# A change to a kernel

A Trainium2 kernel in raw Bass. Each change is traced through the code before it is run; then its result is given, and at the end why.

## The inputs

From the reference program:

~~~python
D_MODEL = 1024
BATCH = 1
SEQ = 512
DEPTH = 2
GRID_W = 64
CTX_LEN = 256
N_MIXERS = 3
CHUNK = 64
CONV_K = 3
Q_BLOCK = 128
ROPE_BASE = 10000.0
EPS = 1e-6
ADA_CHUNKS = 6
GDN_HEADS = 8
GDN_HEAD_K = 128
GDN_HEAD_V = 128
GDN_KW = GDN_HEADS * GDN_HEAD_K
GDN_VW = GDN_HEADS * GDN_HEAD_V
GDN_IN = 2 * GDN_KW + 2 * GDN_VW + 4 * GDN_HEADS
SSD_INNER = 2 * D_MODEL
SSD_HEAD_DIM = 64
SSD_HEADS = SSD_INNER // SSD_HEAD_DIM
SSD_GROUPS = 8
SSD_STATE = 128
SSD_GN = SSD_GROUPS * SSD_STATE
SSD_CONV_CH = SSD_INNER + 2 * SSD_GN
SSD_IN = SSD_INNER + SSD_CONV_CH + 2 * SSD_HEADS
MLA_HEADS = 16
MLA_NOPE = 64
MLA_ROPE = 32
MLA_V = 64
MLA_Q_RANK = 768
MLA_KV_RANK = 256
MLA_IN = MLA_Q_RANK + MLA_KV_RANK + MLA_ROPE
N_EXPERTS = 16
EXPERT_FF = 1024
EC_CAPACITY = 2
F32 = jnp.float32
FOX_HEADS = 8
FOX_HEAD_DIM = 64
FOX_WIDTH = FOX_HEADS * FOX_HEAD_DIM
POOL_WINDOWS = (2, 4, 8, 16)
POOL_GROUPS = len(POOL_WINDOWS)
POOL_WIDTH = D_MODEL - FOX_WIDTH
LRU_WIDTH = D_MODEL
def setup_inputs(seed=0):
    out = dict(first_inputs(seed))
    for name, value in second_inputs(seed + 1).items():
        if name != "x":
            out[name + "_2"] = value
    return out
def setup_inputs(seed=0):
    import zlib
    import numpy as np
    out = dict(_drawn_inputs(seed))
    spreads = {}
    factors = {'gdn_norm_g': 2.979,
     'ssd_conv_b': 3.357,
     'ssd_d': 3.058,
     'od_b_a_2': 58.953,
     'od_b_x_2': 25.003,
     'norm2_g': 2.932}
    for name, (base, spread) in spreads.items():
        noise = np.random.default_rng([zlib.crc32(name.encode()), seed]).standard_normal(out[name].shape)
        drawn = base * np.exp(spread * noise) if base else spread * noise
        out[name] = __import__('jax').numpy.asarray(drawn.astype(out[name].dtype))
    for name, factor in factors.items():
        out[name] = (out[name] * factor).astype(out[name].dtype)
    return out
~~~

## The kernel

This version passes the check below. Parts that the changes do not touch are left out, as marked.

~~~python
from contextlib import ExitStack, contextmanager
import numpy as np
import concourse.bass as bass
from concourse import mybir
F32 = mybir.dt.float32
U32 = mybir.dt.uint32
ALU = mybir.AluOpType
ACT = mybir.ActivationFunctionType
AX = mybir.AxisListType
P = 128
D = 1024
KT = D // P
HALF_K = KT // 2
NX, NC = 512, 256
T = NX + NC
TC, TX = NC // P, NX // P
TT = TC + TX
# ... lines 18 to 23 left out
NE, FF = 16, 1024
# ... lines 25 to 33 left out
TILES = P // GROUP
ORDER = (tuple(range(TT)), tuple(reversed(range(TC))) + tuple(reversed(range(TC, TT))))
class Marks:
    def __init__(self, sem, *names):
        self.sem, self.names = sem, names
# ... lines 39 to 43 left out
    def __init__(self, sem, steps):
        self.sem, self.steps = sem, steps
# ... lines 46 to 48 left out
    def __init__(self, nc, ctx, slots):
        self.slots = slots
        self.buf = ctx.enter_context(nc.sbuf_tensor("weight_ring", [P, slots, SLOT], F32))
        self.extra = None
        self.arrived = [nc.alloc_semaphore(name=f"weights_arrived_{s}") for s in range(2 * slots)]
        self.used = [nc.alloc_semaphore(name=f"weights_used_{s}") for s in range(2 * slots)]
        self.loads, self.index, self.issued = [], {}, 0
        self.slot, self.before, self.times, self.turn = [], [], [], []
        self.last, self.count, self.turns, self.wide, self.next = {}, {}, {}, 0, 0
    def plan(self, name, source, wide=False, slot=None):
# ... lines 59 to 74 left out
        self.last[slot] = n
# ... lines 76 to 81 left out
        slot, sources = self.slot[n], self.loads[n]
        if len(sources) == 1:
            return [self.part(slot, sources[0].shape)]
        _, a, b = sources[0].shape
# ... lines 86 to 89 left out
        sources = self.loads[n]
        if len(sources) == 1:
            return self.parts(n)[0]
        _, a, b = sources[0].shape
# ... lines 94 to 115 left out
    def __init__(self, nc, ctx, dram):
        self.nc, self.ctx, self.dram = nc, ctx, dram
        self.bank = [ctx.enter_context(nc.psum_tensor(f"bank{i}", [P, 512], F32)) for i in range(8)]
        self.stages, self.buffers = 0, 0
    def sb(self, ctx, name, *shape):
        self.buffers += 1
        return ctx.enter_context(self.nc.sbuf_tensor(f"{name}_b{self.buffers}", [P, *shape], F32))
# ... lines 123 to 143 left out
    core.ident = core.sb(ctx, "ident", P)
    core.ones = core.sb(ctx, "ones", P)
    core.tri = core.sb(ctx, "tri", 2, P)
    core.strict = core.sb(ctx, "strict", 2, P)
    core.level = core.sb(ctx, "level", len(LEVELS), P)
    core.iota = core.sb(ctx, "iota", 2 * CAPX)
    core.zero = core.sb(ctx, "zero", 1)
    core.eps = core.sb(ctx, "eps", 1)
    pieces, at = {}, 0
    for name, _ in VECTORS:
# ... lines 154 to 156 left out
    groups = -(-at // P)
    core.cols = core.sb(ctx, "cols", groups * P)
    core.col0 = {name: first for name, (first, _) in pieces.items()}
    width = {n: int(np.prod(dram[n].shape)) for n in HEADED}
    heads = core.sb(ctx, "heads", sum(width.values()))
    core.head, first = {}, 0
    for n in HEADED:
        core.head[n] = heads[:, first:first + width[n]]
        first += width[n]
    core.c2 = core.sb(ctx, "c2", KT, 2)
    copies = []
    for name, (first, n) in pieces.items():
        source, done = flat_rows(dram[name]), 0
# ... lines 170 to 175 left out
        rows = core.sb(own, "vector_rows", groups, P)
# ... lines 177 to 241 left out
def columns(core, name, index=0, count=KT):
    first = core.col0[name] + index * count
    return core.cols[:, first:first + count]
# ... lines 245 to 250 left out
        last = pe.matmul(bank[group, :], core.c32[:, k, :], w[:, k, :], start=(k < TILES), stop=(k >= KT - TILES))
# ... lines 252 to 254 left out
        last = pe.matmul(target[:, 2 * c:2 * c + 2], rows[:, c * P:(c + 1) * P], core.ada_pick[:], start=True, stop=True)
    return last
def ada_bias(core, layer, first, last):
    at = core.col0["ada_b"] + 48 * layer
# ... lines 259 to 268 left out
        rows = core.sb(own, "ada_rows", ADA_FIRST, 512)
# ... lines 270 to 306 left out
class Renorm:
# ... lines 308 to 310 left out
    def __init__(self, core, own, sems, groups, X, ready, bank, junk, xn=None, hT=None, factor=None, shift=None, M=None,
                 gain=None, residual=True, scalar_rows=(0,), free=None):
        names = (self.POST if M else ()) + (self.PRE if hT else ())
        self.sem = dict(zip(names, sems))
        self.core, self.groups, self.X, self.M, self.gain, self.residual = core, groups, X, M, gain, residual
        self.ready, self.bank, self.junk, self.xn, self.hT = ready, bank, junk, xn, hT
        self.factor, self.shift, self.scalar_rows, self.free = factor, shift, scalar_rows, free
        n = sum(len(g) for g in groups)
        self.ss, self.rms, self.inv = (core.sb(own, x, n) for x in ("sum_squares", "rms", "inverse_rms"))
        if M:
            self.post_ss, self.post_rms, self.post_inv = (core.sb(own, x, n) for x in (
                "post_squares", "post_rms", "post_inverse"))
        self.junked = 0
# ... lines 324 to 336 left out
        act.activation(self.junk, source, ACT.Square, accum_out=sums[:, n:n + 1]).then_inc(sem, 1)
# ... lines 338 to 371 left out
    def wait_joined(self, engine, g, q):
        if not self.M:
            self.ready(engine, g, q)
        else:
            engine.wait_ge(self.sem["joined" if self.residual else "gained"], self.first(g) + q + 1)
# ... lines 377 to 407 left out
    def wait_scaled(self, engine, g, q):
        if q in self.scalar_rows:
            engine.wait_ge(self.sem["scaled_on_scalar"], self.on_scalar(g, q))
        else:
            engine.wait_ge(self.sem["scaled_on_vector"], self.on_vector(g, q))
    def turn(self, pe, g, after=None):
# ... lines 414 to 424 left out
    def move_on_scalar(self, act, g):
        for q, n, t in self.rows(g):
            act.wait_ge(self.sem["turned"], 2 * n + 1)
            for k in range(4):
                source, target = self.bank(g, q, 0)[:, k * P:(k + 1) * P], self.hT(t)[:, k, :]
# ... lines 430 to 448 left out
def norm_rows(core, X, groups, sources, hT, factor, shift, xn, last_load, gain_source=None, loaded_before=None):
    names = (Renorm.POST if gain_source is not None else ()) + Renorm.PRE
    G = len(groups)
    with ExitStack() as own, core.stage("gain_loaded", *[f"loaded{g}" for g in range(G)], *names) as (
            block, gain_loaded, *sems):
        loaded, sems = loaded_before or sems[:G], sems[G:]
# ... lines 455 to 461 stand in the diff
        @block.sync
        def _(sp):
            for g in range(G if sources else 0):
                for target, source in sources(g):
                    sp.dma_start(target, source).then_inc(loaded[g], 16)
            if gain is not None:
                sp.dma_start(gain[:], gain_source.partition_broadcast(P)).then_inc(gain_loaded, 16)
# ... lines 469 to 482 left out
                    steps.move_on_scalar(act, g - 1)
            steps.move_on_scalar(act, G - 1)
# ... lines 485 to 493 stand in the diff
                steps.scale_on_vector(dve, g)
                if g:
# ... lines 496 to 505 left out
def conv_project(core, hT, jobs, taps, bias, last_load, side=(), complete=False, skip=None, chain=None):
    nc = core.nc
    with ExitStack() as own, core.stage("projected", "padded", "convolved", "activated", "squared",
# ... lines 509 to 521 left out
        half = T // 2
# ... lines 523 to 686 left out
    def __init__(self, core, own, n, tokens, banks):
        self.core, self.n = core, n
        self.lane = 32 if n <= 32 else 64
        self.tiles = P // self.lane
        self.runs = [(i * (tokens // len(banks)), (i + 1) * (tokens // len(banks))) for i in range(len(banks))]
        self.banks = [core.bank[b] for b in banks]
        self.pad = core.sb(own, "narrow_weight", KT, self.lane)
        self.pick = core.sb(own, "narrow_pick", n)
        self.parts = core.sb(own, "narrow_parts", tokens)
# ... lines 696 to 708 left out
        for (a, b), bank in zip(self.runs, self.banks):
# ... lines 710 to 715 left out
        for r, ((a, b), bank) in enumerate(zip(self.runs, self.banks)):
# ... lines 717 to 725 left out
    def __init__(self, core, ctx, tag, heads):
        self.heads = heads
        self.step = core.sb(ctx, f"{tag}_step", TT, 2, heads)
        self.g = core.sb(ctx, f"{tag}_g", TT, 2, heads)
        self.cum = core.sb(ctx, f"{tag}_cum", TT, 2, heads)
        self.from_start = core.sb(ctx, f"{tag}_from_start", TT, 2, heads)
        self.to_end = core.sb(ctx, f"{tag}_to_end", TT, 2, heads)
        self.whole = core.sb(ctx, f"{tag}_whole", TT, 2, heads)
# ... lines 734 to 736 left out
    def __init__(self, core, own, load, H, bias, a_log, dec, with_beta):
        n = 2 * H
        self.core, self.load, self.H, self.n, self.bias, self.a_log, self.dec = core, load, H, n, bias, a_log, dec
        self.with_beta = with_beta
        self.first = n if with_beta else 0
        width = self.first + n
        self.narrow = Narrow(core, own, width, T, (6, 7))
        self.x, self.ax, self.ex = (core.sb(own, name, TT, n) for name in ("gate_x", "gate_abs", "gate_exp"))
        self.a = core.sb(own, "gate_a", n)
        self.acc = core.bank[4][:, 0:TT * width].rearrange("p (t n) -> p t n", n=width)
        self.sums = core.bank[6][:, 0:TT * n].rearrange("p (t d h) -> p t d h", d=2, h=H)
        self.wholes = core.bank[7][:, 0:TT * n].rearrange("p (t n) -> p t n", n=n)
    def begin(self, sems):
        (self.laid, self.multiplied, self.copied, self.turned, self.on_vector, self.on_scalar, self.summed) = sems
# ... lines 751 to 863 left out
        S = core.sb(own, "d_state", 2, GQ, P)
# ... lines 865 to 1231 left out
def gemm_seven(core, src, groups, tiles, evac, last_load, T, on_scalar=False, tail=None, heads=None):
    nt = len(tiles)
    pairs = nt // 2
    half = pairs * P
# ... lines 1236 to 1241 left out
    with ExitStack() as own, core.stage("token_sums", "weight_sums", "plain", "product", "combined", "first_copied",
                                        "moved", "link", *(tail.names() if tail else ()), *(heads.NAMES if heads else ())) as (
            block, token_sums, weight_sums, plain, product, combined, first_copied, moved, link, *tail_sems):
        S = core.sb(own, "token_block_sums", 3, src.shape[1] // 2, half)
        C = core.sb(own, "product_parts", 2 if on_scalar else 1, 7, HN)
        first = core.sb(own, "first_product", 2, 1, HN)
# ... lines 1248 to 1252 left out
        steps = tail.steps(core, own, tail_sems, row_groups, rows_ready, tail_bank) if tail else None
# ... lines 1254 to 1400 left out
        def _(dve):
# ... lines 1402 to 1429 left out
            def combine(u):
                at = C[:, u % 2 if on_scalar else 0]
# ... lines 1432 to 1445 left out
                dve.tensor_tensor(at[:, 3, :], at[:, 6, :], pair_bank(u, 2)[:, 0, :], ALU.add).then_inc(combined, 1)
# ... lines 1447 to 1449 left out
                dve.tensor_tensor(at[:, 1:3, :], at[:, 5:7, :], pair_bank(u, 3), ALU.add).then_inc(combined, 1)
# ... lines 1451 to 1491 left out
class JoinTail:
    def __init__(self, core, own, X, M, gain_source, hT=None, factor=None, out=None):
        self.core, self.X, self.M, self.gain_source, self.hT = core, X, M, gain_source, hT
        self.factor, self.out = factor, out
        self.gain = core.sb(own, "gain_row", D)
        self.junk = core.sb(own, "squares", D)
    def names(self):
        return ("gain_loaded", "rows_stored") + Renorm.POST + (Renorm.PRE if self.hT is not None else ())
    def steps(self, core, own, sems, groups, ready, bank):
        self.gain_loaded, self.rows_stored, *rest = sems
        hT = self.hT
# ... lines 1503 to 1505 left out
    def load(self, sp):
        sp.dma_start(self.gain[:], self.gain_source.partition_broadcast(P)).then_inc(self.gain_loaded, 16)
    def wait_rows(self, dve):
        pass
    def wait_loaded(self, dve):
        dve.wait_ge(self.gain_loaded, 16)
# ... lines 1512 to 1515 left out
                sp.dma_start(self.out[:, t, :], self.X[:, t, :]).then_inc(self.rows_stored, 16)
    def end(self, sp, groups):
# ... lines 1518 to 1525 stand in the diff
        return self.X[:, t - self.first, :]
    def steps(self, core, own, sems, groups, ready, bank):
        self.rows_loaded, self.normed_stored, *self.rows_stored = sems[:5]
        self.groups = groups
        def free(engine, g, q):
            if self.in_place(g):
                engine.wait_ge(self.rows_stored[g], 32)
        return Renorm(core, own, sems[5:], groups, self.row, ready, bank, self.junk,
# ... lines 1534 to 1539 left out
    def load(self, sp):
        for t in range(self.first, TT):
            sp.dma_start(self.row(t), self.source(t)).then_inc(self.rows_loaded, 16)
    def wait_rows(self, dve):
        dve.wait_ge(self.rows_loaded, 16 * (TT - self.first))
    def store_rows(self, sp, steps, g):
        for q, n, t in steps.rows(g):
            steps.ready(sp, g, q)
            sp.dma_start(self.core.x_dram[t * P:(t + 1) * P, :], self.row(t)).then_inc(self.rows_stored[g], 16)
    def store_normed(self, sp, steps, g):
        for q, n, t in steps.rows(g):
# ... lines 1551 to 1563 stand in the diff
class Heads:
    NAMES = ("gate_spread", "gate_copied", "head_squared", "head_mean", "head_rooted", "head_inverse", "gated",
             "gated_turned", "turned_on_scalar", "turned_on_vector")
    def __init__(self, core, own, y, yT, gate, streams, first):
        self.core, self.y, self.yT, self.gate, self.streams, self.first = core, y, yT, gate, streams, first
        self.z = core.sb(own, "z_part", 4, 512)
        self.evacuated = 0
    def begin(self, own, sems, tiles, cols, moved, combined):
        (self.gate_spread, self.gate_copied, self.squared, self.mean, self.rooted, self.inverse, self.gated,
         self.turned, self.turned_on_scalar, self.turned_on_vector) = sems
        self.tiles, self.cols, self.moved, self.combined = tiles, cols, moved, combined
# ... lines 1575 to 1599 left out
    def turn(self, pe, v, side, banks):
# ... lines 1601 to 1614 left out
class DeltaHeads(Heads):
    def __init__(self, core, own, y, yT, gate):
        super().__init__(core, own, y, yT, gate, 2, 0)
        self.ss = core.sb(own, "head_sums", TT * GH)
        self.rms = core.sb(own, "head_rms", TT * GH)
        self.inv = core.sb(own, "head_inverse", TT * GH)
        self.junk = core.sb(own, "head_squares", GK)
# ... lines 1622 to 1648 left out
    def move_on_scalar(self, act, v, side, banks, rows=(0, 1)):
# ... lines 1650 to 1654 left out
    def move_on_vector(self, dve, v, side, banks, rows=(0, 1)):
# ... lines 1656 to 1666 left out
    def __init__(self, core, own, kept, y, yT, gate):
        super().__init__(core, own, y, yT, gate, 1, TC)
        self.parts = core.sb(own, "row_squares", TX, SI // 512)
        self.rms = core.sb(own, "row_rms", TX)
        self.inv = kept
        self.junk = core.sb(own, "row_junk", 512)
# ... lines 1673 to 1690 left out
    def move_on_scalar(self, act, v, side, banks, rows=(0, 1)):
# ... lines 1692 to 1698 left out
    def move_on_vector(self, dve, v, side, banks, rows=(0, 1)):
# ... lines 1700 to 1722 left out
def add_gated(X, gate, tmp, width=512):
# ... lines 1724 to 1736 left out
def swiglu_up(core, hT, hid, T, loads, last_load):
# ... lines 1738 to 1740 left out
    for g, u, f0, tiles in loads:
        for name, part in ((g, "gate"), (u, "up")):
            units += [(name, part, f0 + c, c, c + 2 == tiles) for c in range(0, tiles, 2)]
    with ExitStack() as own, core.stage("token_sums", "weight_sums", "product", "combined", "activated", "stored",
# ... lines 1745 to 1747 left out
        S = core.sb(own, "swiglu_sums", 2, 4, HK, P)
        C = core.sb(own, "swiglu_parts", 2, 7, HN)
        first = core.sb(own, "swiglu_first", 2, 1, HN)
# ... lines 1751 to 1860 left out
    groups, lead = len(WINDOWS), WINDOWS[-1]
# ... lines 1862 to 1965 left out
    pairs, parts = FH // 2, NX // FD
# ... lines 1967 to 2097 left out
    tiles = LD // P
# ... lines 2099 to 2235 left out
def route(core, hT, sets, layer, rows, row_parts, gates, gate, last_load):
    nt = sum(len(tiles) for tiles, _, _, _ in sets)
    used = sum(cap for _, cap, _, _ in sets)
    groups = used // GROUP
    with ExitStack() as own, core.stage("summed", "dve_done", "exped", "turned", "link", "back", "laid",
# ... lines 2241 to 2258 left out
        runs = [(a, min(a + 4, nt)) for a in range(0, nt, 4)]
# ... lines 2260 to 2292 left out
        def _(dve):
# ... lines 2294 to 2313 left out
            at = 0
            for tiles, cap, first, _ in sets:
                cols = slice(at, at + len(tiles) * P)
                source = affT[0:NE, cols]
                for n in range(cap // 8):
# ... lines 2319 to 2321 left out
                    if n < cap // 8 - 1:
                        target = left[0:NE, n % 2, cols]
                        linked(dve.match_replace(target, best[0:NE, eight], source, -1.0))
                        source = target
# ... lines 2326 to 2351 left out
COLS = D // TILES
# ... lines 2353 to 2359 left out
def expert_order():
    order = []
    for e in range(NE + 1):
        if e < NE:
            order += [(e, part) for part in EXPERT_PARTS[:4]]
# ... lines 2365 to 2371 stand in the diff
    which_of = [which for which, _, cap in parts for _ in range(cap // GROUP)]
    target = core.x_dram.rearrange("t (c n) -> (t c) n", n=COLS)
# ... lines 2374 to 2382 stand in the diff
        sl = core.sb(own, "moe_silu", groups, COLS)
        hid = core.sb(own, "moe_hid", groups, COLS)
        hT = core.sb(own, "moe_hidT", groups, COLS // P, P)
# ... lines 2386 to 2391 stand in the diff
            return core.bank[(6, 7, 3)[g]][:, 0:COLS]
        @block.sync
        def _(sp):
            ring.feed(sp, last_load)
        @block.gpsimd
        def _(pool):
            def fetch(e):
                pool.indirect_dma_start(got[0:slots, e % 2, :], None, core.h_dram,
# ... lines 2400 to 2405 stand in the diff
                    fetch(n + 2)
                if n >= 2:
                    e = n - 2
                    pool.wait_ge(out_made, e + 1)
                    if e:
                        pool.wait_ge(added, 16 * groups * e)
                    for g in range(groups):
                        pool.indirect_dma_start(target, bass.IndirectOffsetOnAxis(row_parts[:, g, e:e + 1], 0),
                                                out[:, e % 2, g, :], None, compute_op=ALU.add).then_inc(added, 16)
            pool.wait_ge(added, 16 * groups * NE)
        @block.tensor
        def _(pe):
            def turn_tokens(e):
                pe.wait_ge(fetched[e % 2], 16 * (e // 2 + 1))
                if e >= 2:
                    pe.wait_ge(hidden_moved, e - 1)
                elif e:
                    pe.wait_ge(tokens_moved, e)
                for k in range(KT):
                    last = pe.transpose(turn[k // HALF_K][:, (k % HALF_K) * slots:(k % HALF_K + 1) * slots],
                                        got[0:slots, e % 2, k * P:(k + 1) * P], core.ident[0:slots, 0:slots])
                last.then_inc(tokens_turned, 1)
            def gate_up(e, n):
                if n == 0:
                    pe.wait_ge(tokens_moved, e + 1)
                    if e:
                        pe.wait_ge(hidden_made, e)
                name = f"moe{layer}_{e}_in{n}"
                ring.wait(pe, name)
                w = ring.view(name)
                for k in range(QUARTER_K):
                    kt = QUARTER_K * n + k
                    for g in range(groups):
                        for c in range(TILES):
                            last = pe.matmul(in_bank(g)[lanes[c], :], xs[:, e % 2, kt, g * GROUP:(g + 1) * GROUP],
                                             w[:, k, :, c * COLS:(c + 1) * COLS], start=(kt == 0),
                                             stop=(kt == KT - 1))
                last.then_inc(ring.used_up(name), 1)
            def turn_hidden(e):
# ... lines 2445 to 2448 left out
                for g in range(groups):
                    for b in range(per):
                        n = g * per + b
                        last = pe.transpose(turn[n // 4][:, (n % 4) * P:(n % 4 + 1) * P],
                                            hid[:, g, b * P:(b + 1) * P], core.ident[:])
                last.then_inc(hidden_turned, 1)
            def down(e):
                pe.wait_ge(hidden_moved, e + 1)
                if e:
                    pe.wait_ge(out_made, e)
                for n in range(2):
                    name = f"moe{layer}_{e}_down{n}"
                    ring.wait(pe, name)
                    w = ring.view(name)
                    for f in range(HALF_K):
                        ft = HALF_K * n + f
                        per = COLS // P
                        for g in range(groups):
                            for c in range(TILES):
                                last = pe.matmul(out_bank(g)[lanes[c], :], hT[:, g, ft % per, lanes[ft // per]],
# ... lines 2469 to 2486 stand in the diff
                ring.done(act, f"moe{layer}_{e}_in3")
                if e:
# ... lines 2489 to 2493 left out
        def _(dve):
            def move_tokens(e):
                dve.wait_ge(tokens_turned, e + 1)
                for k in range(KT):
                    for which, first, cap in parts:
                        here = (k % HALF_K) * slots + first
                        last = dve.tensor_scalar(xs[:, e % 2, k, first:first + cap],
                                                 turn[k // HALF_K][:, here:here + cap],
                                                 core.factor[:, 1, k, which:which + 1],
                                                 core.mod[:, 3 * KT + k, which:which + 1], ALU.mult, ALU.add)
                last.then_inc(tokens_moved, 1)
# ... lines 2505 to 2511 stand in the diff
                    last = dve.scalar_tensor_tensor(out=out[:, e % 2, g, :], in0=out_bank(g),
# ... lines 2513 to 2526 stand in the diff
                    dve.wait_ge(hidden_turned, e)
                for g in range(groups):
# ... lines 2529 to 2534 stand in the diff
                for b, bank in enumerate(turn):
                    some = range(b * 4, min(b * 4 + 4, groups * per))
                    if len(some):
                        last = dve.tensor_copy(
# ... lines 2539 to 2545 stand in the diff
    ACT_FRONT, DVE_FRONT = ["gap", "decay"], ["cbm", "w"]
    with ExitStack() as own, core.stage(
            "pe_front_f", "pe_front_b", "pe_y_f", "pe_y_b", "pe_back_f", "pe_back_b", "act_front_f", "act_front_b",
# ... lines 2549 to 2574 left out
        H = core.sb(own, "s_state", 2, HG, SR, SP_)
        bank = [[core.bank[4 * d + i] for i in range(4)] for d in (FWD, BWD)]
        units = [(s, g) for s in range(TT) for g in range(HG)]
        first = TC * HG
        def wait(engine, marks, u, name):
            engine.wait_ge(marks.sem, marks.at(u, name))
# ... lines 2581 to 2586 left out
        def head(x, d, t, g, r):
            at = SR * (g0 + g) + r
# ... lines 2589 to 2611 left out
        def _(pe):
# ... lines 2613 to 2619 left out
            for n in range(2):
                at = TC * 2 * SH + n * P
                last = pe.transpose(bank[FWD][0][:, n * P:(n + 1) * P], cum[:, at:at + P], core.ident[:])
            last.then_inc(rows_turned, 1)
            for u, (s, g) in enumerate(units):
                f = u - first
                for d in (FWD, BWD):
# ... lines 2627 to 2631 left out
                    pe.transpose(bank[d][1][:, 0:P], BT[:, g, cols], core.ident[:]).then_inc(peb[d].sem, 1)
# ... lines 2633 to 2751 left out
    def columns_of(name, w, count, first=0, width=512):
# ... lines 2753 to 2774 left out
        for layer, j in SIDE_TILES[half][tiles]:
            ring.plan(f"ada{layer}_{j}", by_k(dram["ada_w"][layer], j * 512, (j + 1) * 512), slot=2)
    for half in range(2):
        for n, (part, tiles) in enumerate((("q", slice(0, 1)), ("k", slice(1, 5)), ("v", slice(5, None)))):
# ... lines 2779 to 2814 left out
def tile_cols(t, first=0):
    return slice((t - first) * P, (t - first + 1) * P)
def first_norm(core, own, source, last_load, X=None):
    hT = core.sb(own, "hT", KT, T)
    groups = [[t, t + 1] for t in range(0, TT, 2)]
    with ExitStack() as inner:
        before = core.input_loaded if X is not None else None
        X = core.sb(inner, "X", TT, D) if X is None else X
        xn = core.sb(inner, "xn", TT, D)
# ... lines 2824 to 2832 left out
def gdn_layer(core, kept):
    O = kept.rearrange("p (t h c) -> p t h c", t=TT, h=GH)
    with ExitStack() as own:
        hT = first_norm(core, own, None, f"ada0_{ADA_FIRST - 1}", kept.rearrange("p (t n) -> p t n", t=TT))
        with ExitStack() as scans:
# ... lines 2838 to 2840 left out
            taps, tiles = core.col0["gdn_conv_w"], 3 * GH
# ... lines 2842 to 2859 left out
        gate = core.sb(own, "gate", 2, D)
# ... lines 2861 to 2864 left out
        X = core.sb(own, "X", TT, D)
# ... lines 2866 to 2871 left out
def ssd_layer(core, kept):
    Y = kept.rearrange("p (t h c) -> p t h c", t=TX, h=SH)
    with ExitStack() as own:
        hT = first_norm(core, own, lambda t: core.x_dram[t * P:(t + 1) * P, :], f"moe0_{NE - 1}_down1")
        with ExitStack() as scans:
            dec = Decays(core, scans, "ssd", SH)
            chain = ("ssd_dt", SH, core.head["ssd_dt_bias"], core.head["ssd_a_log"], dec, False)
            taps, tiles = core.col0["ssd_conv_w"], (SI + 2 * SG * SN) // P
# ... lines 2880 to 2903 left out
        inv = core.sb(own, "ssd_inverse", TX)
        gate = core.sb(own, "gate", 1, D)
        yT = core.sb(own, "ssd_yT", SI // P, NX)
        with ExitStack() as sums:
# ... lines 2908 to 2925 stand in the diff
    if nt == TT:
        sets.insert(0, (list(range(TC)), CAPC, CAPX, 0))
        parts.append((1, CAPX, CAPC))
    with ExitStack() as own:
        core.ring.extra = core.sb(own, "weight_ring_extra", core.ring.slots, SLOT)
        rows = own.enter_context(core.nc.sbuf_tensor(f"slot_rows_{layer}", [P, NE], U32))
        groups = sum(cap for _, cap, _, _ in sets) // GROUP
        row_parts = own.enter_context(core.nc.sbuf_tensor(f"slot_row_parts_{layer}", [P, groups, NE], U32))
# ... lines 2934 to 2940 stand in the diff
def swiglu_layer(core, X, M, hT, layer, following):
    with ExitStack() as own:
        hid = core.sb(own, "hidden", DFF // P, NX)
        n = -(-DFF // 512)
        loads = [(f"ffn{layer}_gate{j}", f"ffn{layer}_up{j}", 4 * j, min(4, DFF // P - 4 * j)) for j in range(n)]
        T = M[:].rearrange("p t n -> p (t n)").rearrange("p (i k n) -> p i k n", i=4, n=NX // 2)
# ... lines 2947 to 2952 left out
def even_layer(core, X, M, hT, following):
    with ExitStack() as own:
        catT = core.sb(own, "mixedT", KT, NX)
        with ExitStack() as inner:
            QT = core.sb(inner, "qT", 4, NX)
            KTt = core.sb(inner, "kT", 4, NX)
            U = core.sb(inner, "u", len(WINDOWS), WINDOWS[-1] + NX)
# ... lines 2960 to 2966 left out
def odd_layer(core, X, M, hT, following):
    with ExitStack() as own:
        gate = core.sb(own, "lru_gate", KT, NX)
        raw = core.sb(own, "lru_raw", KT, 3 + NX)
        xr = core.sb(own, "lru_x", KT, NX)
        y = core.sb(own, "lru_y", KT, NX)
        odd_mix(core, hT, raw, xr, gate, y, "od_in1")
# ... lines 2974 to 2988 stand in the diff
        even_layer(core, X, M, hT, normed_by("ffn_pre_g_2", 0))
        swiglu_layer(core, X, M, hT, 0, normed_by("mix_pre_g_2", 1))
        odd_layer(core, X, M, hT, normed_by("ffn_pre_g_2", 1))
        swiglu_layer(core, X, M, hT, 1, {"out": token_major(out[0])})
def program(nc, dram, out):
    with ExitStack() as ctx:
        core = Core(nc, ctx, dram)
        core.ring = Ring(nc, ctx, 3)
        core.x_dram = nc.dram_tensor("residual", (T, D), F32, kind="Internal").ap()
        core.row_dram = nc.dram_tensor("decay_rows", ((TT - TC) * 2 * SH, P), F32, kind="Internal").ap()
# ... lines 2999 to 3002 left out
        with ExitStack() as first_layer:
# ... lines 3004 to 3006 left out
            with ExitStack() as conditioning:
                core.c32 = core.sb(conditioning, "c_padded", KT, GROUP)
                core.ada_pick = core.sb(conditioning, "ada_pick", 2)
                kept = core.sb(conditioning, "heads_out", TT * D)
                core.input_loaded = [nc.alloc_semaphore(name=f"input_rows_loaded_{g}") for g in range(TT // 2)]
                ada(core, kept[:].rearrange("p (t n) -> p t n", t=TT))
                gdn_layer(core, kept[:])
                moe_layer(core, 0, list(range(TT)), kept[:].rearrange("p (k n) -> p k n", k=KT))
        core.mod, core.factor = second
# ... lines 3016 to 3023 stand in the diff
          "ssd_norm_g", "ssd_w_out", "final_norm_g", "mix_pre_g_2", "mix_post_g_2", "ffn_pre_g_2",
          "ffn_post_g_2", "ffn_w_gate_2", "ffn_w_up_2", "ffn_w_down_2", "ev_w_in_2", "ev_b_f_2",
          "ev_pool_w_2", "ev_pool_scale_2", "ev_w_out_2", "od_w_in_2", "od_conv_w_2", "od_conv_b_2",
          "od_w_a_2", "od_b_a_2", "od_w_x_2", "od_b_x_2", "od_lam_2", "od_w_out_2"]
def kernel(**inputs):
# ... lines 3029 to 3032 left out
    for name in INPUTS:
        a = np.ascontiguousarray(inputs[name])
        arrays[f"in_{name}"] = a
        dram[name] = nc.dram_tensor(f"in_{name}", a.shape, F32, kind="ExternalInput").ap()
# ... lines 3037 to 3040 left out
~~~

## The check

Each version is built for the chip and then run in the instruction-level simulator with its race detector on. The run must end, and the outputs must be finite and agree with the reference within bounds. A version can fail by a data race, a semaphore race, a deadlock, NaN or inf, wrong values, a read of memory that it has not written, or a refusal by the build. The simulator fills memory that was never written with NaN and refuses most reads of bytes that still belong to an earlier tile.

## Change 1, to the kernel above

~~~diff
--- before.py
+++ after.py
@@ -455,7 +455,8 @@
         gain = core.sb(own, "gain_row", D) if gain_source is not None else None
         junk = core.sb(own, "squares", D)
         def ready(engine, g, q):
-            engine.wait_ge(loaded[g], 16 * len(groups[g]))
+            if sources or loaded_before:
+                engine.wait_ge(loaded[g], 16 * len(groups[g]))
         steps = Renorm(core, own, sems, groups, X, ready, lambda g, q, i: core.bank[4 * (g % 2) + 2 * q + i], junk[:],
                        xn, hT, factor, shift, X if gain is not None else None,
                        gain[:] if gain is not None else None, residual=False)
@@ -485,9 +486,10 @@
         @block.vector
         def _(dve):
             if gain is not None:
-                dve.wait_ge(gain_loaded, 16)
                 for g in range(G):
                     steps.post_inverse(dve, g)
+                    if g == 0:
+                        dve.wait_ge(gain_loaded, 16)
                     steps.join(dve, g)
             for g in range(G):
                 steps.pre_inverse(dve, g)
@@ -1518,8 +1520,9 @@
         if self.out is not None:
             sp.wait_ge(self.rows_stored, 16 * TX)
 class RouteTail:
-    def __init__(self, core, X, source, first, xn, hT, junk):
+    def __init__(self, core, X, source, first, xn, hT, junk, keep=False):
         self.core, self.X, self.source, self.first, self.xn, self.hT, self.junk = core, X, source, first, xn, hT, junk
+        self.keep = keep
     def names(self):
         return ("rows_loaded", "normed_stored", "rows_stored0", "rows_stored1", "rows_stored2") + Renorm.PRE
     def row(self, t):
@@ -1551,13 +1554,14 @@
             steps.wait_scaled(sp, g, q)
             sp.dma_start(self.core.h_dram[t * P:(t + 1) * P, :], steps.xn(g, q, t)).then_inc(self.normed_stored, 16)
     def store(self, sp, steps, g):
-        self.store_rows(sp, steps, g)
+        if not self.keep:
+            self.store_rows(sp, steps, g)
         if g:
             self.store_normed(sp, steps, g - 1)
         if g == len(steps.groups) - 1:
             self.store_normed(sp, steps, g)
     def end(self, sp, groups):
-        for g in range(groups):
+        for g in range(0 if self.keep else groups):
             sp.wait_ge(self.rows_stored[g], 32)
         sp.wait_ge(self.normed_stored, 32 * groups)
 LAG = 3
@@ -2365,7 +2369,7 @@
         if e:
             order += [(e - 1, part) for part in EXPERT_PARTS[4:]]
     return order
-def moe(core, layer, parts, rows, row_parts, gates, gate, last_load):
+def moe(core, layer, parts, rows, row_parts, gates, gate, last_load, X=None):
     ring = core.ring
     slots = sum(cap for _, _, cap in parts)
     groups = slots // GROUP
@@ -2374,9 +2378,9 @@
     lanes = [slice(c * GROUP, (c + 1) * GROUP) for c in range(TILES)]
     with ExitStack() as own, core.stage("fetched_even", "fetched_odd", "tokens_turned", "tokens_moved", "activated",
                                         "hidden_made", "hidden_turned", "hidden_moved", "out_made", "added",
-                                        "gates_laid") as (
+                                        "gates_laid", "numbered", "floated", "picked", "placed", "summed") as (
             block, fetched_even, fetched_odd, tokens_turned, tokens_moved, activated, hidden_made, hidden_turned,
-            hidden_moved, out_made, added, gates_laid):
+            hidden_moved, out_made, added, gates_laid, numbered, floated, picked, placed, summed):
         fetched = (fetched_even, fetched_odd)
         got = core.sb(own, "moe_tokens", 2, D)
         xs = core.sb(own, "xs", 2, KT, slots)
@@ -2386,6 +2390,12 @@
         out = core.sb(own, "moe_out", 2, groups, COLS)
         og = core.sb(own, "moe_out_gate", 2, COLS)
         turn = (core.bank[4], core.bank[5])
+        if X is not None:
+            token = core.sb(own, "token_row_parts", NX)
+            wanted = core.sb(own, "wanted_row_parts", groups, NE)
+            pick = core.sb(own, "pick", 2, groups, NX)
+        def place_bank(e, t, half):
+            return core.bank[(0 if e == NE - 1 and t % 2 else 2) + half]
         def in_bank(g):
             return core.bank[g]
         def out_bank(g):
@@ -2400,6 +2410,14 @@
                                         bass.IndirectOffsetOnAxis(rows[0:slots, e:e + 1], 0)).then_inc(fetched[e % 2], 16)
             fetch(0)
             fetch(1)
+            if X is not None:
+                for c in range(TILES):
+                    pool.iota(token[lanes[c], :], [[TILES, NX]], base=NC * TILES + c, channel_multiplier=0,
+                              allow_small_or_imprecise_dtypes=True).then_inc(numbered, 1)
+                for e in range(2, NE):
+                    pool.wait_ge(tokens_turned, e - 1)
+                    fetch(e)
+                return
             for n in range(NE + 2):
                 if n + 2 < NE:
                     pool.wait_ge(tokens_turned, n + 1)
@@ -2469,18 +2487,39 @@
                                                  w[:, f, c * COLS:(c + 1) * COLS], start=(ft == 0),
                                                  stop=(ft == KT - 1))
                     last.then_inc(ring.used_up(name), 1)
+            def place_rows(e, t):
+                n = TX * e + t
+                if t == 0:
+                    pe.wait_ge(out_made, e + 1)
+                    pe.wait_ge(picked, e + 1)
+                free = n - 1 if e == NE - 1 and t else n
+                if free:
+                    pe.wait_ge(summed, free)
+                for g in range(groups):
+                    for c in range(TILES):
+                        at = (c % 2) * COLS
+                        last = pe.matmul(place_bank(e, t, c // 2)[:, at:at + COLS],
+                                         pick[lanes[c], e % 2, g, t * P:(t + 1) * P], out[lanes[c], e % 2, g, :],
+                                         start=(g == 0), stop=(g == groups - 1))
+                last.then_inc(placed, 1)
             turn_tokens(0)
             for e in range(NE):
-                gate_up(e, 0)
-                gate_up(e, 1)
-                if e + 1 < NE:
-                    turn_tokens(e + 1)
-                gate_up(e, 2)
-                gate_up(e, 3)
+                for n in range(4):
+                    if X is not None and e >= 2:
+                        place_rows(e - 2, n)
+                    gate_up(e, n)
+                    if n == 1 and e + 1 < NE:
+                        turn_tokens(e + 1)
                 if e:
                     down(e - 1)
                 turn_hidden(e)
+            if X is not None:
+                for t in range(TX):
+                    place_rows(NE - 2, t)
             down(NE - 1)
+            if X is not None:
+                for t in range(TX):
+                    place_rows(NE - 1, t)
         @block.scalar
         def _(act):
             for e in range(NE):
@@ -2505,7 +2544,10 @@
             def store_out(e):
                 ring.done(dve, f"moe{layer}_{e}_down1")
                 if e >= 2:
-                    dve.wait_ge(added, 16 * groups * (e - 1))
+                    if X is None:
+                        dve.wait_ge(added, 16 * groups * (e - 1))
+                    else:
+                        dve.wait_ge(placed, TX * (e - 1))
                 if e == 0:
                     dve.wait_ge(gates_laid, 1)
                 for g in range(groups):
@@ -2513,14 +2555,39 @@
                                                     scalar=gates[:, g, e:e + 1], in1=og[:, which_of[g], :],
                                                     op0=ALU.mult, op1=ALU.mult)
                 last.then_inc(out_made, 1)
+            def pick_tokens(e):
+                if e == 0:
+                    dve.wait_ge(numbered, TILES)
+                    dve.wait_ge(floated, 1)
+                if e >= 2:
+                    dve.wait_ge(placed, TX * (e - 1))
+                for g in range(groups):
+                    last = dve.tensor_scalar(pick[:, e % 2, g, :], token[:], wanted[:, g, e:e + 1], None, ALU.is_equal)
+                last.then_inc(picked, 1)
+            def add_rows(e, t):
+                dve.wait_ge(placed, TX * e + t + 1)
+                if e:
+                    dve.wait_ge(summed, TX * (e - 1) + t + 1)
+                for half in range(2):
+                    x = X[:, t, half * 512:(half + 1) * 512]
+                    last = dve.tensor_tensor(x, x, place_bank(e, t, half)[:], ALU.add)
+                last.then_inc(summed, 1)
+            if X is not None:
+                dve.tensor_copy(wanted[:], row_parts[:]).then_inc(floated, 1)
             for which in sorted(set(which_of)):
                 for c in range(TILES):
                     last = dve.tensor_copy(og[lanes[c], which, :], gate[lanes[c], which, c * COLS:(c + 1) * COLS])
             last.then_inc(gates_laid, 1)
             move_tokens(0)
             for e in range(NE):
+                if X is not None and e >= 2:
+                    add_rows(e - 2, 0)
+                    add_rows(e - 2, 1)
                 if e + 1 < NE:
                     move_tokens(e + 1)
+                if X is not None and e >= 2:
+                    add_rows(e - 2, 2)
+                    add_rows(e - 2, 3)
                 ring.done(dve, f"moe{layer}_{e}_in3")
                 dve.wait_ge(activated, e + 1)
                 if e:
@@ -2529,6 +2596,8 @@
                     last = dve.tensor_tensor(hid[:, g, :], sl[:, g, :], in_bank(g)[:, COLS:2 * COLS], ALU.mult)
                 last.then_inc(hidden_made, 1)
                 if e:
+                    if X is not None:
+                        pick_tokens(e - 1)
                     store_out(e - 1)
                 dve.wait_ge(hidden_turned, e + 1)
                 per = COLS // P
@@ -2539,7 +2608,14 @@
                             hT[:].rearrange("p g b c -> p (g b c)")[:, some[0] * P:(some[-1] + 1) * P],
                             bank[:, 0:len(some) * P])
                 last.then_inc(hidden_moved, 1)
+            if X is not None:
+                for t in range(TX):
+                    add_rows(NE - 2, t)
+                pick_tokens(NE - 1)
             store_out(NE - 1)
+            if X is not None:
+                for t in range(TX):
+                    add_rows(NE - 1, t)
 HG = SG // 2
 def ssd_scan(core, BT, CT, XS, Y, dec, g0, last_load):
     PE_BACK, POOL_BACK, DVE_OUT = ["bturn", "state"], ["te", "fade"], ["within", "scaled", "out"]
@@ -2908,18 +2984,18 @@
             heads = BlockHeads(core, sums, inv[:], kept.rearrange("p (t n) -> p t n", t=TX), yT[:], gate[:])
             gemm_seven(core, hT[:, :, NC:], [[(f"ssd_z{j}", KT)] for j in range(SI // 512)], range(TC, TT),
                        heads.evacuate, "ssd_z3", block_sums(core, sums), on_scalar=True, heads=heads)
-        X = core.sb(own, "X", TX, D)
+        X = kept[:, TX * D:].rearrange("p (t n) -> p t n", t=TX)
+        xn = core.sb(own, "xn", TX, D)
         tmp = core.sb(own, "gated", 512)
         groups = [[(f"ssd_out{j}_{n}", KT) for n in range(SI // D)] for j in range(2)]
-        xn = kept[:, TX * D:].rearrange("p (t n) -> p t n", t=TX)
         squares = hT[:].rearrange("p k n -> p (k n)")[:, 4 * HALF_K * 256:4 * HALF_K * 256 + D]
         tail = RouteTail(core, X, lambda t: core.x_dram[t * P:(t + 1) * P, :], TC, lambda g, q, t: xn[:, t - TC, :],
-                         kept[:, 0:TX * D].rearrange("p (k n) -> p k n", k=KT), squares)
+                         kept[:, 0:TX * D].rearrange("p (k n) -> p k n", k=KT), squares, keep=True)
         gemm_seven(core, yT[:], groups, range(TC, TT), add_scaled(lambda t: X[:, t - TC, :], gate, inv, tmp), "ssd_out1_1",
                    as_block_sums(hT[:]), tail=tail)
 def token_major(x):
     return x.rearrange("(t p) n -> p t n", p=P)
-def moe_layer(core, layer, tiles, hT):
+def moe_layer(core, layer, tiles, hT, X=None):
     nt = len(tiles)
     sets = [(list(range(TC, TT)), CAPX, 0, NC)]
     parts = [(0, 0, CAPX)]
@@ -2934,7 +3010,7 @@
         gates = core.sb(own, "slot_gates", groups, NE)
         gate = core.sb(own, "gate", 2, D)
         route(core, hT, sets, layer, rows, row_parts, gates, gate, f"router{layer}")
-        moe(core, layer, parts, rows, row_parts, gates, gate, f"moe{layer}_{NE - 1}_down1")
+        moe(core, layer, parts, rows, row_parts, gates, gate, f"moe{layer}_{NE - 1}_down1", X)
         core.ring.extra = None
 def copy_parts(M):
     return lambda dve, linked, j, r, t, part: dve.tensor_copy(M[:, t, j * 512:(j + 1) * 512], part)
@@ -2974,15 +3050,12 @@
         tail = JoinTail(core, own, X, M, core.dram["mix_post_g_2"][1], **following)
         gemm_seven(core, y[:], [[(f"od_out{j}", KT)] for j in range(2)], range(TX), copy_parts(M), "od_out1",
                    as_block_sums(hT[:]), tail=tail)
-def second_part(core, out):
+def second_part(core, out, X, hT):
     with ExitStack() as own:
-        X = core.sb(own, "X", TX, D)
         M = core.sb(own, "mixed", TX, D)
-        hT = core.sb(own, "hT", KT, NX)
         groups = [[t, t + 1] for t in range(0, TX, 2)]
         norm_rows(core, lambda t: X[:, t, :], groups,
-                  lambda g: [(X[:, t, :], core.x_dram[NC + t * P:NC + (t + 1) * P, :]) for t in groups[g]],
-                  lambda t: hT[:, :, tile_cols(t)], lambda t: columns(core, "mix_pre_g_2", 0), None,
+                  None, lambda t: hT[:, :, tile_cols(t)], lambda t: columns(core, "mix_pre_g_2", 0), None,
                   lambda g, q, t: M[:, t, :], f"moe1_{NE - 1}_down1", core.dram["final_norm_g"])
         def normed_by(name, layer):
             return {"hT": hT, "factor": columns(core, name, layer)}
@@ -3016,8 +3089,10 @@
         with ExitStack() as second_layer:
             kept = core.sb(second_layer, "heads_out", TX * SI)
             ssd_layer(core, kept[:])
-            moe_layer(core, 1, list(range(TC, TT)), kept[:, 0:TX * D].rearrange("p (k n) -> p k n", k=KT))
-        second_part(core, out)
+            X = kept[:, TX * D:].rearrange("p (t n) -> p t n", t=TX)
+            hT = kept[:, 0:TX * D].rearrange("p (k n) -> p k n", k=KT)
+            moe_layer(core, 1, list(range(TC, TT)), hT, X)
+            second_part(core, out, X, hT)
 INPUTS = ["x", "c", "ctx", "c_ctx", "ada_w", "ada_b", "norm1_g", "norm2_g", "router_w", "moe_w_gate",
           "moe_w_up", "moe_w_down", "gdn_w_in", "gdn_conv_w", "gdn_a_log", "gdn_dt_bias", "gdn_norm_g",
           "gdn_w_out", "ssd_w_in", "ssd_conv_w", "ssd_conv_b", "ssd_a_log", "ssd_dt_bias", "ssd_d",
~~~

### Trace

1. Hunks in order.
 - `norm_rows`: `ready` waits only with `sources or loaded_before`; the wait on `gain_loaded` moves behind `post_inverse(dve, 0)`.
 - `RouteTail`: `keep` skips `store_rows` and the `rows_stored` waits in `end`.
 - `moe`: takes `X`; adds semaphores `numbered`, `floated`, `picked`, `placed`, `summed`; buffers `token`, `wanted`, `pick`; `place_bank` on banks 2, 3 and also 0, 1.
 - Pool: iota instead of the DMA accumulate.
 - PE: `place_rows`.
 - DVE: `pick_tokens`, `add_rows`, and `store_out` waits on `placed`.
 - SSD layer: `X` moves to the upper half of `kept`, `xn` becomes its own buffer.
 - `second_part`: receives `X` and `hT` inside `second_layer`.

2. Norm change. With `sources` None nothing loads X in that stage, and X is complete from the earlier MoE stage. The old wait would have had no increment, and it is gone. The gain row is first used by `steps.join(dve, 0)`, and `dve.wait_ge(gain_loaded, 16)` stands before it. This closes.

3. RouteTail with `keep=True`. Does anyone still wait on `rows_stored`? `free` does: `if self.in_place(g): engine.wait_ge(self.rows_stored[g], 32)`. The body of `in_place` is left out. In the SSD call `xn` is a separate buffer from X, so no in-place write exists there, but the deciding line is unseen. `end` uses range(0) for rows and still waits for `normed_stored`.

4. Memory of `kept`. It has 8192 floats per partition. `hT` takes 0:4096, X takes 4096:8192; these are disjoint. The heads' y values were read in the earlier `gemm_seven` stage, as the old `xn` there also required. X in `second_part` is the same slice, so the residual is written by the tail and then by `add_rows`. The new `xn` has the size of the old X. In `moe`, `pick` adds 2*2*512*4 = 8192 bytes, `token` 2048, `wanted` 128. The full total cannot be formed.

5. Constants. The layer-1 call has one set. The iota covers 512 tokens, and `lanes[c]` are 32 partitions with TILES = 4, so GROUP = 32 and COLS = 256. With capacity 2 and 16 experts, CAPX = 2*512/16 = 64, so `groups` = 2. Banks: `in_bank` 0, 1; `out_bank` 6, 7; `turn` 4, 5; `place_bank` 2, 3. Nothing else uses 2 and 3.

6. Row numbers. `token[lanes[c], j]` = 4*j + 256*4 + c, which is (NC + j)*4 + c, the row index of `"t (c n) -> (t c) n"`. `wanted` is the float copy of `row_parts`; the values stay under 3072, so they are exact. DVE waits `numbered` >= 4 and `floated` >= 1 before the first comparison. The writes cover all 128 partitions.

7. Semaphore trips.
 - e=2: PE `place_rows(0,0)` waits `out_made` 1 and `picked` 1, both made by DVE in its trip 1. `place_rows(0,1)` waits `summed` 1, from `add_rows(0,0)`. `place_rows(0,2)` waits 2, and DVE adds tile 1 before `move_tokens(3)`. `turn_tokens(3)` comes before `place_rows(0,2)`, so `move_tokens(3)` is fed, then `add_rows(0,2)` gives `summed` 3 for `place_rows(0,3)`. No cycle.
 - e=15: DVE adds expert 13, then `pick_tokens(14)` and `store_out(14)` wait `placed` 52 = experts 0 to 12. Slot 0 was last read by expert 12, so that suffices.
 - Tail: `place_rows(14,t)` needs `out_made` 15, then `down(15)` needs `hidden_moved` 16. DVE adds expert 14, then `pick_tokens(15)` waits `placed` 56, which is reached. No cycle.

8. Last expert's banks. t=0 has n=60 and waits `summed` 60. t=1 uses banks 0, 1 and waits 60; their last readers finished before `hidden_made` 16, which precedes `hidden_moved` 16. t=2 waits 61, the release of banks 2, 3. t=3 waits 62, the release of banks 0, 1. This closes.

9. Other neighbours. Pool `fetch(e)` waits `tokens_turned` e-1, so the slot of e-2 has been read. `add_rows(e,t)` waits for the prior sum of the same row tile, `summed` 4(e-1)+t+1. Each DVE add reads one PSUM input and one SBUF input, which is allowed. `out` and `pick` operands both start at partition 32c, a legal row tile.

10. Are the accumulations of `place_rows` sound? For each tile the order is g outer, c inner, with `at = (c % 2) * COLS` and `start=(g == 0)`. Take t=0, bank 2:
 - g=0, c=0: start, writes columns 0:256, 128 partitions, bits set there.
 - g=0, c=1: start, writes columns 256:512 of the same bank. PSUM — Partial Sum Buffer in the Trainium skill says a starting matmul clears the bits of the whole 2 KiB bank over the quadrants it writes. M is 128, so all four quadrants are cleared, and columns 0:256 lose their bits while their data stays.
 - g=1, c=0: no start, bits clear in 0:256, so it overwrites instead of adding.
 - g=1, c=1: bits set in 256:512, so it adds.
 Bank 3 behaves alike for c=2 and c=3.

11. What is lost? Slots of group 0 (the first 32 chosen tokens per expert) vanish in model columns 0:256 and 512:768. A token selected only in group 0 receives from group 1 a one-hot row of zeros there, so a finite 0 replaces its expert output. Half of the slots in half of the columns lose their contribution for all 16 experts. No later line restores it; `add_rows` adds the bank as it is.

12. Does existing code show the same interleave safely? `gate_up` starts four c in one bank, but on `lanes[c]`, separate quadrants, and the zero region is per quadrant. That form does not cover the new one.

13. A second matter: c=0 and c=1 are different row tiles (K=32 at partitions 0 and 32) into one bank and the same quadrants, with nothing between them. The Trainium skill's PSUM page says such writes can run together and collide. Both are on the PE queue, where matmuls keep issue order, so an access-order detector may see them as ordered. This is a possible bank conflict, dependent on how overlap is modelled.

14. Weighing. The slot handshakes, operand ranges and bank releases close. The lost partial sum in step 10 follows from the bit rule on every schedule and on a chip yields finite wrong numbers. The row-tile conflict of step 13 ranks second, and the unseen `in_place` third. The forecast is wrong values.

Verdict before the run: it gives wrong values (chance of passing: 27 in 100).

### Result

The version failed with a data race.

~~~text
PsumBankConflict: PSUM bank conflict (core 0): PE WRITE(bank2) and the earlier PE WRITE(bank2) both use PSUM bank 2, partitions 0-31, and nothing orders them: the earlier instruction is PE instruction #10003 and engine PE is only synchronized with PE instructions through #9998. PSUM collision: two Tensor Engine matmuls from different row tiles (stationary operands at SBUF partitions 0 and 32, tiling mode 32x128) write the same PSUM bank quadrant (partitions 0-127 and 0-127) without ordering. The PE array runs different row tiles of one tiling mode concurrently; on trn2 this is NRT error 1004 (PSUM_COLLISION) at 4 or more fp32 columns per matmul and silently wrong sums at 1-2 columns.
Prior Instruction I-22887 :  PE Matmult wait:S[picked_s20]>=1 out=[dt.float32@bank2_set:[[512, 128], [1, 256]]] in=[dt.float32@moe_out_b233_set:[[1024, 32], [1, 256]], dt.float32@pick_b237_set:[[2048, 32], [1, 128]]] start_tensor_calc=True stop_tensor_calc=False tile_size=(32, 128) tile_position=(0, 0) 
Current Instruction I-22888 :  PE Matmult out=[dt.float32@bank2_set+256:[[512, 128], [1, 256]]] in=[dt.float32@moe_out_b233_set+32768:[[1024, 32], [1, 256]], dt.float32@pick_b237_set+65536:[[2048, 32], [1, 128]]] start_tensor_calc=True stop_tensor_calc=False tile_size=(32, 128) tile_position=(32, 0) 
~~~

## Trying a fix

Step 13 found this fault. Instructions I-22887 and I-22888 are its c=0 and c=1 matmuls into bank 2; PE is synchronized only through #9998, before #10003. Step 10's lost partial sums sit in the same `place_rows` loop and must be cured with it.

~~~diff
--- before.py
+++ after.py
@@ -2379,7 +2379,8 @@
     with ExitStack() as own, core.stage("fetched_even", "fetched_odd", "tokens_turned", "tokens_moved", "activated",
                                         "hidden_made", "hidden_turned", "hidden_moved", "out_made", "added",
-                                        "gates_laid", "numbered", "floated", "picked", "placed", "summed") as (
+                                         "gates_laid", "numbered", "floated", "picked", "half_placed", "placed",
+                                         "summed") as (
             block, fetched_even, fetched_odd, tokens_turned, tokens_moved, activated, hidden_made, hidden_turned,
-            hidden_moved, out_made, added, gates_laid, numbered, floated, picked, placed, summed):
+            hidden_moved, out_made, added, gates_laid, numbered, floated, picked, half_placed, placed, summed):
         fetched = (fetched_even, fetched_odd)
         got = core.sb(own, "moe_tokens", 2, D)
@@ -2496,11 +2497,14 @@
                 if free:
                     pe.wait_ge(summed, free)
-                for g in range(groups):
-                    for c in range(TILES):
-                        at = (c % 2) * COLS
-                        last = pe.matmul(place_bank(e, t, c // 2)[:, at:at + COLS],
-                                         pick[lanes[c], e % 2, g, t * P:(t + 1) * P], out[lanes[c], e % 2, g, :],
-                                         start=(g == 0), stop=(g == groups - 1))
-                last.then_inc(placed, 1)
+                for side in range(2):
+                    at = side * COLS
+                    if side:
+                        pe.wait_ge(half_placed, n + 1)
+                    for c in range(side, TILES, 2):
+                        for g in range(groups):
+                            last = pe.matmul(place_bank(e, t, c // 2)[:, at:at + COLS],
+                                             pick[lanes[c], e % 2, g, t * P:(t + 1) * P], out[lanes[c], e % 2, g, :],
+                                             start=(g == 0), stop=(g == groups - 1))
+                    last.then_inc(placed if side else half_placed, 1)
             turn_tokens(0)
             for e in range(NE):
~~~

Row tiles 0 and 2 now use separate banks, and tiles 1 and 3 start only after `half_placed` reaches n + 1. Both groups of one c run back to back, so no start clears an open sum. The wait counts earlier PE work only and cannot close a cycle; `placed` still rises once per tile. Risks are one more semaphore, a detector that distrusts PE completion order, and a fault hidden later, such as the SBUF total or the row numbers. Chance of passing: 85 in 100.

The patched version passed the check.

The run confirms that the wait on `half_placed` gives PE the missing order and that the output values agree; the patched version was not run on a chip. The patch cures the conflict, and keeping both groups of one c together also closes the sum of step 10, though neither part was run alone. It gives up the overlap of row tiles 0 and 2 with row tiles 1 and 3.

## Why change 1 failed

The deciding rule is in the message and also on the PSUM page of the Trainium skill: different row tiles must not write one bank × quadrant together, and disjoint columns do not help. The page measured error 1004 at four or more columns, and these writes have 256. On a chip these writes would raise that error.

Before the change no matmul placed rows: the Pool queue added `out` to `target` by DMA. The matmuls of `gate_up` and `down` contract all 128 partitions, so they have no separate row tiles.

The trace in hindsight. Step 13 had the real pair and the real rule, then discounted it: "Both are on the PE queue, where matmuls keep issue order, so an access-order detector may see them as ordered." The Trainium skill's TensorE page shows such tiles overlapping, about 4 ns apart at the start. In-order start and end is therefore no protection. Step 14 then ranked the conflict second, although it arises at g=0, c=1, before the lost sum of step 10 can appear at g=1.

Step 9 called the operands "a legal row tile" after checking only their start partitions, not the shared output bank. Step 12 contrasted `gate_up` by output quadrants only, and did not look at its contraction.

Step 10's bit clearing follows from the PSUM page, and `stop_tensor_calc=False` at g=0 fits two groups. Its numerical effect was never seen in a run, since the failing version stopped at the second matmul of `place_rows`. The patched version lacks that fault: c=1 and c=3 still start in a bank that holds the sum of c=0 or c=2, but that sum is complete by then, and a start clears bits and not data.

To carry over. When matmuls of one tiling mode run on different row tiles (here 32-partition slices of the contraction), check that no two of them write the same PSUM bank and quadrant without a wait or an explicit drain between them; PE queue order and disjoint columns do not protect them. Check also whether a second start in that bank clears an open group's bits.
